# A change to a kernel

A Trainium2 kernel in raw Bass. Each change is traced through the code before it is run; then its result is given, and at the end why.

## The inputs

From the reference program:

~~~python
D_MODEL = 1024
BATCH = 1
SEQ = 512
DEPTH = 1
CHUNK = 64
D_MIX = D_MODEL
D_GMLP = D_MIX // 2
GMLP_GROUPS = 4
GMLP_GROUP_DIM = D_GMLP // GMLP_GROUPS
GMLP_BLOCK = 128
D_SB = D_MIX - D_GMLP
SB_HEADS = 8
SB_HEAD_DIM = D_SB // SB_HEADS
SB_QBLOCK = 128
N_EXPERTS = 64
TOP_K = 8
N_GROUPS = 8
TOPK_GROUPS = 4
D_EXPERT = D_MODEL // 4
D_SHARED = D_EXPERT
ROUTED_SCALE = 2.5
EPS = 1e-6
D_IN = 2 * D_GMLP + 3 * D_SB
kernel_name = 'hybrid_gmlp_stickbreak_moe_block'
_drawn_inputs = setup_inputs
def setup_inputs(seed: int = 0) -> dict:
    key = jax.random.key(seed)
    ks = jax.random.split(key, 24)
    n = lambda k, shape, s: jax.random.normal(k, shape, jnp.float32) * s
    L, D, E, F = DEPTH, D_MODEL, N_EXPERTS, D_EXPERT
    return {
        'x': n(ks[0], (BATCH, SEQ, D), 1.0),
        'c': n(ks[1], (BATCH, D), 1.0),
        'w_ada': n(ks[2], (L, D, 6 * D), 0.5 * D ** -0.5),
        'b_ada': n(ks[3], (L, 6 * D), 0.02),
        'g_pre_mix': 1.0 + n(ks[4], (L, D), 0.02),
        'w_in': n(ks[5], (L, D, D_IN), D ** -0.5),
        'ln_sgu_g': 1.0 + n(ks[6], (L, D_GMLP), 0.02),
        'ln_sgu_b': n(ks[7], (L, D_GMLP), 0.02),
        'w_spatial': n(ks[8], (L, GMLP_GROUPS, GMLP_BLOCK, GMLP_BLOCK), GMLP_BLOCK ** -0.5),
        'b_spatial': 1.0 + n(ks[9], (L, GMLP_GROUPS, GMLP_BLOCK), 0.1),
        'g_branch': 1.0 + n(ks[10], (L, D_MIX), 0.02),
        'w_out': n(ks[11], (L, D_MIX, D), D_MIX ** -0.5),
        'g_post_mix': 1.0 + n(ks[12], (L, D), 0.02),
        'g_pre_ffn': 1.0 + n(ks[13], (L, D), 0.02),
        'w_router': n(ks[14], (L, D, E), D ** -0.5),
        'router_bias': n(ks[15], (L, E), 0.01),
        'w_gate': n(ks[16], (L, E, D, F), D ** -0.5),
        'w_up': n(ks[17], (L, E, D, F), D ** -0.5),
        'w_down': n(ks[18], (L, E, F, D), F ** -0.5),
        'ws_gate': n(ks[19], (L, D, D_SHARED), D ** -0.5),
        'ws_up': n(ks[20], (L, D, D_SHARED), D ** -0.5),
        'ws_down': n(ks[21], (L, D_SHARED, D), D_SHARED ** -0.5),
        'g_post_ffn': 1.0 + n(ks[22], (L, D), 0.02),
    }
def setup_inputs(seed=0):
    import zlib
    import numpy as np
    out = dict(_drawn_inputs(seed))
    spreads = {}
    factors = {'g_pre_mix': 3.143,
     'ln_sgu_g': 6.824,
     'ln_sgu_b': 7.047,
     'g_branch': 4.027,
     'g_post_mix': 3.784,
     'g_post_ffn': 8.0}
    for name, (base, spread) in spreads.items():
        noise = np.random.default_rng([zlib.crc32(name.encode()), seed]).standard_normal(out[name].shape)
        drawn = base * np.exp(spread * noise) if base else spread * noise
        out[name] = __import__('jax').numpy.asarray(drawn.astype(out[name].dtype))
    for name, factor in factors.items():
        out[name] = (out[name] * factor).astype(out[name].dtype)
    return out
~~~

## The kernel

This version passes the check below. Parts that the changes do not touch are left out, as marked.

~~~python
from contextlib import ExitStack
import concourse.bass as bass
from concourse import mybir
F32 = mybir.dt.float32
F32R = mybir.dt.float32r
BF16 = mybir.dt.bfloat16
I32 = mybir.dt.int32
U32 = mybir.dt.uint32
ALU = mybir.AluOpType
ACT = mybir.ActivationFunctionType
AX_X = mybir.AxisListType.X
P = 128
D = 1024
# ... lines 14 to 19 stand in the diff
HD = 64
CHUNK = 64
E = 64
# ... lines 23 to 26 left out
F = 256
KF = F // P
# ... lines 29 to 32 left out
BANK = 512
OVER = TOPK * T // P
# ... lines 35 to 38 left out
def block_kernel(nc, x, c, w_ada, b_ada, g_pre_mix, w_in, ln_sgu_g, ln_sgu_b, w_spatial, b_spatial,
                 g_branch, w_out, g_post_mix, g_pre_ffn, w_router, router_bias, w_gate, w_up,
                 w_down, ws_gate, ws_up, ws_down, g_post_ffn, out):
    with ExitStack() as ctx:
        def sem(name):
            return ctx.enter_context(nc.semaphore(name))
        base = 16512
        def at(name, shape, dt, off):
            return nc.alloc_sbuf_tensor_at(name, shape, dt, offset=base + off)
        KB = 1024
# ... lines 49 to 51 left out
        yall = at("yall", [P, TT, 9, D], F32, 0)
        ada = at("ada", [P, 2, 2, D], F32, 0)
        acc = at("acc", [P, 2, D], F32, 16 * KB)
# ... lines 55 to 64 stand in the diff
        vv = at("vv", [P, TT, 512], F32, 128 * KB)
        wsd = at("wsd", [P, KF, D], F32, 40 * KB)
        ga1 = at("ga1", [P, D], F32, 136 * KB)
        a2 = at("a2", [P, D], F32, 140 * KB)
        wo = at("wo", [P, KD, D], F32, 48 * KB)
        beta = at("beta", [P, 2, 1280], F32, 32 * KB)
        rest = at("rest", [P, 2, 1280], F32, 80 * KB)
        wsgu = at("wsgu", [P, 2, KD, F], F32, 80 * KB)
        xs = at("xs", [P, TT, D], F32, 144 * KB)
# ... lines 74 to 82 stand in the diff
        ysb = at("ysb", [P, D], F32, 172 * KB)
        b2 = at("b2", [P, D], F32, 176 * KB)
        ga2 = at("ga2", [P, D], F32, 180 * KB)
# ... lines 86 to 110 left out
        wsp = at("wsp", [P, GROUPS, P], F32, small0 + 1280)
        wspt = at("wspt", [P, GROUPS, P], F32, small0 + 3328)
# ... lines 113 to 126 left out
        sc_col = small("sc_col", [P, KD], F32)
        a1c = small("a1c", [P, KD], F32)
        b1c = small("b1c", [P, KD], F32)
# ... lines 130 to 132 left out
        gb = small("gb", [P, KD], F32)
        bsp = small("bsp", [P, GROUPS], F32)
        rb = small("rb", [P, E], F32)
        wr = at("wr", [P, KD, E], F32, 36 * KB)
        stat = small("stat", [P, 6, TT], F32)
        var = small("var", [P, 6, TT], F32)
        root = small("root", [P, 6, TT], F32)
        rs = small("rs", [P, 6, TT], F32)
        nt = small("nt", [P, TT], F32)
# ... lines 142 to 169 left out
        ps = ctx.enter_context(nc.psum_tensor("ps", [P, 8 * BANK], F32))
        def bank(b, n=1):
            return ps[:, b * BANK:(b + n) * BANK]
        h_rows = nc.dram_tensor("h_rows", [T, D], F32, kind="Internal").ap()
        y_rows = nc.dram_tensor("y_rows", [9 * T, D], F32, kind="Internal").ap()
        c_in = sem("c_in")
        x_in = [sem(f"x_in{t}") for t in range(TT)]
        vec_in = sem("vec_in")
# ... lines 178 to 184 stand in the diff
        wr_in = sem("wr_in")
        const_ok = sem("const_ok")
        pool_step = sem("pool_step")
# ... lines 188 to 196 left out
        acc_ok = sem("acc_ok")
        mod_mm = sem("mod_mm")
        row_ok = sem("row_ok")
        ab_ok = sem("ab_ok")
        h1_tr = sem("h1_tr")
        h1_act = sem("h1_act")
        h1_dve = sem("h1_dve")
        wsp_tr = sem("wsp_tr")
        wsp_ok = sem("wsp_ok")
        proj_mm = sem("proj_mm")
        proj_ev = sem("proj_ev")
        vmean_ok = sem("vmean_ok")
        vn_ok = sem("vn_ok")
        mixed_mm = sem("mixed_mm")
        og_ok = sem("og_ok")
        og_tr = sem("og_tr")
        og_ev = sem("og_ev")
# ... lines 214 to 220 left out
        o_ev = sem("o_ev")
# ... lines 222 to 227 left out
        h2_out = [sem(f"h2_out{s}") for s in range(2)]
# ... lines 229 to 279 left out
        win_v = w_in.rearrange("(p k) n -> p k n", k=KD)
        wo_v = w_out.rearrange("(k p) n -> p k n", p=P)
        wg_v = w_gate.rearrange("e (p k) f -> e p (k f)", k=KD)
        wu_v = w_up.rearrange("e (p k) f -> e p (k f)", k=KD)
        wd_v = w_down.rearrange("e (p k) n -> e p (k n)", k=KF)
# ... lines 285 to 293 stand in the diff
        AOFF = {j: ZOFF[TT - 1 - j] for j in range(TT)}
        AW = {j: T - P * j for j in range(TT)}
        ST_X, ST_VS, ST_V, ST_G, ST_S, ST_O = range(6)
# ... lines 297 to 299 left out
            return tile[:, bass.ds(slot, 1), piece, c0:c1].rearrange("p s f -> p (s f)")
        def pair_out(ac, A, ct):
            ac.wait_ge(o_mm, 2 * ct + 2)
# ... lines 303 to 309 stand in the diff
            sp.dma_start(c_col[:, :], c.rearrange("(p k) -> p k", k=KD)).then_inc(c_in, 16)
            for t in range(TT):
                sp.dma_start(xs[:, t, :], x[t * P:(t + 1) * P, :]).then_inc(x_in[t], 16)
            for n in range(4 * len(CHUNKS)):
                g, q = CHUNKS[n // 4], n % 4
                if n >= 2:
                    sp.wait_ge(ada_used, n - 1)
                if n == 12:
                    sp.wait_ge(row_ok, 1)
                    sp.dma_start(grow[:, :], g_pre_ffn.partition_broadcast(P)).then_inc(grow_in, 16)
                if n == 20:
                    sp.wait_ge(row_ok, 3)
                    sp.dma_start(grow[:, :], g_post_ffn.partition_broadcast(P)).then_inc(grow_in, 16)
                sp.dma_start(ada[:, n % 2, :, :], ada_v[:, 2 * q:2 * q + 2, g * D:(g + 1) * D])\
# ... lines 324 to 330 stand in the diff
            def load(e, slot, sems, before):
                for p_ in range(3):
                    before(p_)
                    load_piece(e, slot, sems, p_)
            def freed(n):
                sp.wait_ge(hi_ok, n)
                sp.wait_ge(lo_dve, n)
                sp.wait_ge(lo_pool, n)
# ... lines 339 to 341 left out
            for t in range(TT):
                sp.wait_ge(h2_ok, t + 1)
                sp.dma_start(h_rows[t * P:(t + 1) * P, :], h2p[:, t % 2].rearrange("p k q -> p (k q)"))\
                  .then_inc(h2_out[t % 2], 16)
            sp.wait_ge(lg_mm, 1)
            load_piece(1, 1, w_in_sem[1], 1)
            for t in range(TT):
                sp.wait_ge(sdn_ev, t + 1)
                sp.dma_start(y_rows[8 * T + t * P:8 * T + (t + 1) * P, :], ysh[:, t % 2, :])\
                  .then_inc(ysh_out[t % 2], 16)
            load_piece(1, 1, w_in_sem[1], 2)
            with sp.Fori(1, E // 2) as i:
                for s in range(2):
                    load(i * 2 + s, s, w_in_sem[s], lambda p_: freed(i * 6 + (3 * s - 5 + p_)))
            sp.wait_ge(over_ok, 1)
# ... lines 357 to 361 left out
            sp.wait_ge(scattered, n * 16 + 16 * E)
            for t in range(TT):
                if t == 0:
                    sp.wait_ge(ysh_out[0], 16 * TT // 2)
                    sp.wait_ge(ysh_out[1], 16 * TT // 2)
                sp.dma_start(yall[:, t], y_v[t]).then_inc(y_in[t], 16)
            for t in range(TT):
                sp.wait_ge(out_ok, t + 1)
                sp.dma_start(out[t * P:(t + 1) * P, :], xs[:, t, :]).then_inc(out_done, 16)
            sp.wait_ge(out_done, 16 * TT)
        @block.gpsimd
        def _(gp):
            step = [0]
            def then(ins):
                step[0] += 1
                ins.then_inc(pool_step, 1)
                gp.wait_ge(pool_step, step[0])
            last_row, last_routed = gp.to_reg(T - 1), gp.to_reg(TOPK * T - 1)
            def pick(tile, op, fill, pattern, mult, base_=0):
                return gp.affine_select(out=tile, in_=tile, compare_op=op, fill=fill, base=base_,
                                        pattern=pattern, channel_multiplier=mult)
# ... lines 383 to 390 left out
            then(gp.iota(iote[:, :], [[0, 1]], base=0, channel_multiplier=1, allow_small_or_imprecise_dtypes=True))
            pick(ident[:, :], ALU.not_equal, 1.0, [[-1, P]], 1)
            pick(identb[:, :], ALU.not_equal, 1.0, [[-1, P]], 1)
# ... lines 394 to 408 stand in the diff
            ins.then_inc(restart_ok, 1)
            for k in range(0, KD, 4):
# ... lines 411 to 424 left out
            gp.sem_inc(const_ok, 1)
            def gather(b):
                gp.wait_ge(idx_ok, b + 1)
                gp.sem_inc(gather_go, 1)
# ... lines 429 to 431 left out
            def scatter(b):
                gp.wait_ge(y_ok, b + 1)
                gp.wait_ge(idxs_ok, b + 1)
                gp.sem_inc(scatter_go, 1)
# ... lines 436 to 453 left out
            gp.wait_ge(h2_out[0], 16 * TT // 2)
            gp.wait_ge(h2_out[1], 16 * TT // 2)
# ... lines 456 to 472 left out
            gp.sem_inc(fill_ok, 1)
# ... lines 474 to 483 left out
        def _(ac):
            A = nc.scalar.activation
            step = [0]
            def then(ins):
                step[0] += 1
                ins.then_inc(a_step, 1)
                ac.wait_ge(a_step, step[0])
            def load(dst, src):
                ac.dma_start(dst, src).then_inc(vec_in, 16)
# ... lines 493 to 495 left out
            load(wsp[:, :, :], w_spatial.rearrange("g i j -> i g j"))
            with nc.allow_non_contiguous_dma(reason="two short vectors by column"):
                load(gb[:, :], g_branch.rearrange("(k p) -> p k", p=P))
                load(bsp[:, :], b_spatial.rearrange("g i -> i g"))
            load(lng[:, :], ln_sgu_g.partition_broadcast(P))
            load(lnb[:, :], ln_sgu_b.partition_broadcast(P))
            load(ga1[:, :], b_ada[GA1 * D:(GA1 + 1) * D].partition_broadcast(P))
            load(a2[:, :], b_ada[SC2 * D:(SC2 + 1) * D].partition_broadcast(P))
            load(b2[:, :], b_ada[SH2 * D:(SH2 + 1) * D].partition_broadcast(P))
            load(ga2[:, :], b_ada[GA2 * D:(GA2 + 1) * D].partition_broadcast(P))
# ... lines 506 to 508 left out
            A(sc_col[:, :], c_col[:, :], ACT.Silu).then_inc(sc_ok, 1)
            roots = [0]
            def take_root(st, c0=0, c1=TT):
                roots[0] += 1
                ac.wait_ge(var_ok, roots[0])
                A(root[:, st, c0:c1], var[:, st, c0:c1], ACT.Sqrt).then_inc(root_ok, 1)
            for t in range(TT):
                ac.wait_ge(x_in[t], 16)
                ins = A(junk[:, :], xs[:, t, :], ACT.Square, accum_out=stat[:, ST_X, t:t + 1])
# ... lines 518 to 555 stand in the diff
                    if h >= 2:
                        ac.wait_ge(att_tr, h - 1)
                    A(beta[:, h % 2], ps[:, 0:1280], ACT.Sigmoid).then_inc(beta_ok, 1)
                    A(rest[:, h % 2], ps[:, 0:1280], ACT.Sigmoid, scale=-1.0).then_inc(beta_ok, 1)
                if h >= 1:
# ... lines 561 to 564 left out
                    A(at_sb[:, g % 2, :], ps[:, 3 * BANK:3 * BANK + 1280], ACT.Copy).then_inc(a_ok, 1)
                if h >= 3 and h % 2 == 1:
                    pair_out(ac, A, (h - 3) // 2)
            pair_out(ac, A, 3)
            take_root(ST_X)
            def shared_silu(t):
# ... lines 571 to 573 left out
                A(sg[:, :], bank(SH_BANK[t])[:, 0:F], ACT.Silu).then_inc(ssg_ok, 1)
            def shared_evac(t):
# ... lines 576 to 578 left out
                A(sht[:, t % 2], bank(6)[:, 0:F].rearrange("p (k q) -> p k q", k=KF), ACT.Copy)\
                    .then_inc(sat_ev, 1)
            def shared_rows(t):
# ... lines 582 to 584 left out
                A(ysh[:, t % 2, :], bank(4, 2), ACT.Copy).then_inc(sdn_ev, 1)
            def high(b, wslot, rslot, piece, landed):
                ac.wait_ge(*landed)
                A(part(whi, wslot, piece, 0, 2048), raw[:, rslot, piece, :], ACT.Copy).then_inc(hi_ok, 1)
            for t in range(TT):
# ... lines 590 to 596 left out
                A(o_sb[:, t % 2, :], pa, ACT.Copy, scale=rs[:, ST_G, t:t + 1]).then_inc(wo_a, 1)
                ac.wait_ge(wo_o, t + 1)
                A(junk[:, :], o_sb[:, t % 2, :], ACT.Square, accum_out=stat[:, ST_S, t:t + 1]).then_inc(sumsq, 1)
                take_root(ST_S, t, t + 1)
                ac.wait_ge(wo_x, t + 1)
                A(junk[:, :], xs[:, t, :], ACT.Square, accum_out=stat[:, ST_O, t:t + 1]).then_inc(sumsq, 1)
# ... lines 603 to 624 left out
            def silu(b):
                ac.wait_ge(gu_mm, b + 1)
                A(sg[:, :], bank(2)[:, 0:F], ACT.Silu).then_inc(silu_ok, 1)
            def ht_high(b):
                ac.wait_ge(ht_tr, b + 1)
                A(hthi[:, :, :], bank(0, 2).rearrange("p (k q) -> p k q", k=KD), ACT.Copy).then_inc(hthi_ok, 1)
            def y_out(b):
                ac.wait_ge(scattered, b * 16)
                A(ysb[:, :], bank(4, 2), ACT.Copy).then_inc(y_ok, 1)
            def one(b, wslot, rslot, landed, first):
# ... lines 635 to 637 left out
                if first >= 1:
                    if first == 1:
                        ac.wait_ge(gu_mm, b)
                        A(sg[:, :], bank(2)[:, 0:F], ACT.Silu).then_inc(silu_ok, 1)
# ... lines 642 to 651 left out
                if first == 2:
                    A(ysb[:, :], bank(4, 2), ACT.Copy).then_inc(y_ok, 1)
# ... lines 654 to 674 left out
            for t in range(TT):
                ac.wait_ge(ysum_ok, t + 1)
                A(junk[:, :], yall[:, t, 0, :], ACT.Square, accum_out=stat[:, ST_S, t:t + 1]).then_inc(sumsq, 1)
                take_root(ST_S, t, t + 1)
        @block.tensor
        def _(pe):
            mm = pe.matmul
            def transpose(o, i):
                return pe.transpose(o, i, ident[:, :])
            pe.wait_ge(const_ok, 1)
            pe.wait_ge(z_ok, TT)
            def h1_transposes(k):
                for t in range(TT):
                    ins = transpose(bank(k % 6)[:, t * P:(t + 1) * P], z1[:, t, k, :])
                ins.then_inc(h1_tr, 1)
            for k in range(6):
                h1_transposes(k)
            for ch in range(2):
                pe.wait_ge(acc_ok, ch + 1)
                cols = acc[:, ch, :].rearrange("p (q k) -> p k q", k=KD)
                for k in range(KD):
                    ins = mm(ps[:, 6 * BANK + ch * KD + k:6 * BANK + ch * KD + k + 1], cols[:, k, :],
                             ones[:, 0:1], start=True, stop=True)
# ... lines 698 to 711 stand in the diff
                    pe.wait_ge(row_ok, ch - 2)
                for hf in range(2):
# ... lines 714 to 748 stand in the diff
                    pe.wait_ge(beta_ok, 2 * h)
                for t in (3, 2, 0, 1):
                    mm(ps[:, ZOFF[t]:ZOFF[t] + ZW[t]], qt[r0:r0 + HD, ct, t * P:(t + 1) * P],
                       kt[r0:r0 + HD, ct, 0:ZW[t]], start=(t != 0), stop=True, skip_group_check=True)
                for t in (3, 2, 0, 1):
                    o = ZOFF[t] + P * t
                    ins = mm(ps[:, o:o + P], identb[:, :], negmask[:, :], start=False, stop=True,
                             skip_group_check=True)
                ins.then_inc(z_mm, 1)
            def weights_tr(h):
# ... lines 759 to 761 left out
                for t in range(TT):
                    for j in range(t + 1):
                        o = 3 * BANK + AOFF[j] + P * (t - j)
                        i = ZOFF[t] + P * j
                        ins = transpose(ps[:, o:o + P], beta[:, h % 2, i:i + P])
                ins.then_inc(att_tr, 1)
            def values_mm(h):
                r0, ct = HD * (h % 2), h // 2
                pe.wait_ge(a_ok, h + 1)
                if h % 2 == 0 and h >= 2:
                    pe.wait_ge(o_ev, ct)
# ... lines 773 to 777 left out
            def squares_mm(ct):
                pe.wait_ge(o_ev, ct + 1)
                for t in range(TT):
                    ins = mm(ps[:, 7 * BANK + 4 * t + ct:7 * BANK + 4 * t + ct + 1], sq[:, t * P:(t + 1) * P],
# ... lines 782 to 793 left out
            def out_proj(t):
                b0 = (t % 2) * 4
# ... lines 796 to 799 left out
                if t >= 2:
                    pe.wait_ge(h2_ev, t - 1)
# ... lines 802 to 808 stand in the diff
                pe.wait_ge(h2_ok, t + 1)
                for k in range(KD):
                    ins = transpose(ps[:, (t % 2) * 4 * BANK + k * P:(t % 2) * 4 * BANK + (k + 1) * P],
                                    h2p[:, t % 2, k, :])
                ins.then_inc(h2_tr, 1)
            def router(t):
                pe.wait_ge(h2_ev, t + 1)
                for k in range(KD):
                    ins = mm(ps[:, 2 * BANK + t * E:2 * BANK + (t + 1) * E], h2t[:, k, t * P:(t + 1) * P],
# ... lines 818 to 820 left out
            def shared_up(t):
                if t == 3:
                    pe.wait_ge(sact_ok, 1)
                for k in range(KD):
                    ins = mm(bank(SH_BANK[t]), h2t[:, k, t * P:(t + 1) * P], wsgu[:, :, k, :],
# ... lines 826 to 958 left out
        def _(v):
            V = nc.vector
            step = [0]
            def then(ins):
                step[0] += 1
                ins.then_inc(v_step, 1)
                v.wait_ge(v_step, step[0])
            sums = [0]
            vars_ = [0]
            def factor(st, width, c0=0, c1=TT, src=None, wait=True):
                if wait:
                    sums[0] += 1
                    v.wait_ge(sumsq, sums[0])
                vv_, rr, r = var[:, st, c0:c1], root[:, st, c0:c1], rs[:, st, c0:c1]
                V.tensor_scalar(vv_, stat[:, st, c0:c1] if src is None else src, 1.0 / width, EPS,
                                ALU.mult, ALU.add).then_inc(var_ok, 1)
                vars_[0] += 1
                v.wait_ge(root_ok, vars_[0])
                then(V.reciprocal(r, rr))
                then(V.tensor_tensor(nt[:, c0:c1], r, r, ALU.mult))
                then(V.tensor_tensor(nt[:, c0:c1], nt[:, c0:c1], vv_, ALU.mult))
                then(V.tensor_scalar(nt[:, c0:c1], nt[:, c0:c1], -0.5, 1.5, ALU.mult, ALU.add))
                then(V.tensor_tensor(r, r, nt[:, c0:c1], ALU.mult))
            factor(ST_X, D)
            for t in range(TT):
                V.tensor_scalar(z1[:, t].rearrange("p k q -> p q k"),
# ... lines 985 to 1012 stand in the diff
            then(V.scalar_tensor_tensor(out=a1c[:, :], in0=m[:, 0:KD], scalar=1.0, in1=bsc[:, :],
                                        op0=ALU.add, op1=ALU.add))
# ... lines 1015 to 1027 stand in the diff
                    ins = V.scalar_tensor_tensor(out=dst[:, :], in0=bank(6, 2), scalar=1.0, in1=dst[:, :],
                                                 op0=ALU.add, op1=ALU.add)
                else:
                    ins = V.tensor_tensor(dst[:, :], bank(6, 2), dst[:, :], ALU.add)
                if gain:
                    then(ins)
# ... lines 1034 to 1064 stand in the diff
            for h in range(HEADS):
                v.wait_ge(beta_ok, 2 * h + 2)
                then(V.tensor_tensor_scan(rest[:, h % 2, ::-1], rest[:, h % 2, ::-1], restart[:, ::-1], 1.0,
                                          ALU.mult, ALU.max))
                V.tensor_tensor(beta[:, h % 2, 0:1279], beta[:, h % 2, 0:1279], rest[:, h % 2, 1:1280], ALU.mult)\
                    .then_inc(att_ok, 1)
            v.wait_ge(ss_mm, 4)
            then(V.tensor_reduce(stat[:, ST_X, :],
                                 ps[:, 7 * BANK:7 * BANK + 16].rearrange("p (t c) -> p t c", t=TT), AX_X, ALU.add))
            factor(ST_X, DG, wait=False)
            v.sem_inc(rs_sb_ok, 1)
            for t in range(TT):
                o = o_sb[:, t % 2, :]
                pb = ps[:, ((t % 2) * 4 + 2) * BANK:((t % 2) * 4 + 4) * BANK]
                v.wait_ge(wo_a, t + 1)
                V.scalar_tensor_tensor(out=o, in0=pb, scalar=rs[:, ST_X, t:t + 1], in1=o,
                                       op0=ALU.mult, op1=ALU.add).then_inc(wo_o, 1)
                factor(ST_S, D, t, t + 1)
                then(V.scalar_tensor_tensor(out=o, in0=o, scalar=rs[:, ST_S, t:t + 1], in1=ga1[:, :],
                                            op0=ALU.mult, op1=ALU.mult))
                V.tensor_tensor(xs[:, t, :], xs[:, t, :], o, ALU.add).then_inc(wo_x, 1)
                factor(ST_O, D, t, t + 1)
                then(V.scalar_tensor_tensor(out=o, in0=xs[:, t, :], scalar=rs[:, ST_O, t:t + 1], in1=a2[:, :],
                                            op0=ALU.mult, op1=ALU.mult))
                if t >= 2:
                    v.wait_ge(h2_out[t % 2], 16)
                    v.wait_ge(h2_tr, t - 1)
                V.tensor_tensor(h2p[:, t % 2].rearrange("p k q -> p q k"),
                                o.rearrange("p (q k) -> p q k", k=KD),
                                b2[:, :].rearrange("p (q k) -> p q k", k=KD), ALU.add).then_inc(h2_ok, 1)
            def shared_act(t):
# ... lines 1096 to 1098 left out
                V.tensor_tensor(act_s[:, :, :].rearrange("p k q -> p q k"),
                                bank(SH_BANK[t])[:, F:2 * F].rearrange("p (q k) -> p q k", k=KF),
                                sg[:, :].rearrange("p (q k) -> p q k", k=KF), ALU.mult).then_inc(sact_ok, 1)
# ... lines 1102 to 1170 left out
            def over_select():
# ... lines 1172 to 1180 left out
                V.tensor_scalar(jm[:, :], jm[:, :], -float(P), None, ALU.mult).then_inc(selx_ok, 1)
            def over_tables():
                v.wait_ge(over_mm, 1)
                V.tensor_copy(offs[:, :], ps[:, 6 * BANK + 128:6 * BANK + 128 + OVER])
                V.tensor_copy(eid[:, :], ps[0:1, 6 * BANK + 64:6 * BANK + 64 + OVER]).then_inc(over_ok, 1)
# ... lines 1186 to 1190 left out
            def onehot(b):
                src = vtab[:, :, b, :] if isinstance(b, int) else \
# ... lines 1193 to 1198 left out
            def tables(b):
# ... lines 1200 to 1214 left out
                v.sem_inc(idx_ok, 1)
            def low(b, wslot, rslot, piece):
                v.wait_ge(hi_ok, b * 3 + (piece + 1))
                c1 = 2048 - POOL_K * 256
                V.tensor_tensor(part(wlo, wslot, piece, 0, c1), raw[:, rslot, piece, 0:c1],
                                part(whi, wslot, piece, 0, c1).bitcast(F32), ALU.subtract).then_inc(lo_dve, 1)
            def times_up(b):
                v.wait_ge(silu_ok, b + 1)
                V.scalar_tensor_tensor(out=act_s[:, :, :].rearrange("p k q -> p q k"),
                                       in0=sg[:, :].rearrange("p (q k) -> p q k", k=KF), scalar=col(gater, b),
                                       in1=bank(2)[:, F:2 * F].rearrange("p (q k) -> p q k", k=KF),
                                       op0=ALU.mult, op1=ALU.mult).then_inc(act_ok, 1)
            def ht_low(b):
                v.wait_ge(hthi_ok, b + 1)
                V.tensor_tensor(htlo[:, :, :], bank(0, 2).rearrange("p (k q) -> p k q", k=KD),
                                hthi[:, :, :].bitcast(F32), ALU.subtract).then_inc(htlo_ok, 1)
            def acts_split(b):
                v.wait_ge(at_tr, b + 1)
                src = bank(3)[:, 0:F].rearrange("p (k q) -> p k q", k=KF)
                V.tensor_copy(acthi[:, :, :], src).then_inc(acthi_ok, 1)
                v.wait_ge(acthi_ok, b + 1)
                V.tensor_tensor(actlo[:, :, :], src, acthi[:, :, :].bitcast(F32), ALU.subtract).then_inc(actlo_ok, 1)
# ... lines 1237 to 1240 left out
            def one(b, wslot, rslot, first):
# ... lines 1242 to 1248 left out
                low(b, wslot, rslot, 2)
                if first >= 1:
                    acts_split(b - 1)
# ... lines 1252 to 1257 stand in the diff
            shared_act(3)
            one(0, 0, 0, 0)
            over_count()
# ... lines 1261 to 1277 left out
            for t in range(TT):
                v.wait_ge(y_in[t], 16)
                for r in range(1, 9):
                    ins = V.tensor_tensor(yall[:, t, 0, :], yall[:, t, 0, :], yall[:, t, r, :], ALU.add)
# ... lines 1282 to 1285 left out
                V.tensor_tensor(xs[:, t, :], xs[:, t, :], yall[:, t, 0, :], ALU.add).then_inc(out_ok, 1)
# ... lines 1287 to 1306 left out
~~~

## The check

Each version is built for the chip and then run in the instruction-level simulator with its race detector on. The run must end, and the outputs must be finite and agree with the reference within bounds. A version can fail by a data race, a semaphore race, a deadlock, NaN or inf, wrong values, a read of memory that it has not written, or a refusal by the build. The simulator fills memory that was never written with NaN and refuses most reads of bytes that still belong to an earlier tile. The race detector takes semaphore waits and drains, with what follows from them, as order. Queue order serves between TensorE's matmuls and transposes, except in the row-tile case below; on another engine it does not order a compute instruction's write after an earlier compute instruction's read, whatever the distance. It also counts as data races, when nothing orders them, two engines on one PSUM bank and 32-partition quadrant, reads included; two matmuls from different row tiles of one tiling mode into one bank and quadrant; and two Pool instructions in which different Q7 cores both read or both write the same 16 partitions, the cores being counted from each operand's start partition. A wait on an engine's compute instruction covers its earlier compute instructions. Most reads of SBUF or PSUM bytes last written under another tensor's name are refused, padding included.

## Change 1, to the kernel above

~~~diff
--- before.py
+++ after.py
@@ -14,6 +14,7 @@
 T = 512
 TT = T // P
 KD = D // P
+KH = KD // 2
 DG = 512
 GROUPS = 4
 HEADS = 8
@@ -55,10 +56,14 @@
         grow = at("grow", [P, D], F32, 24 * KB)
         lng = at("lng", [P, DG], F32, 28 * KB)
         lnb = at("lnb", [P, DG], F32, 30 * KB)
-        win3 = at("win3", [P, KD, 512], F32, 32 * KB)
-        win012 = at("win012", [P, 3, KD, 512], F32, 48 * KB)
-        h1t = at("h1t", [P, KD, T], F32, 96 * KB)
-        mixt = at("mixt", [P, KD, T], F32, 96 * KB)
+        h1hi = at("h1hi", [P, KD, T], F32R, 32 * KB)
+        h1lo = at("h1lo", [P, KD, T], F32R, 96 * KB)
+        wraw = at("wraw", [P, 2, KH, 512], F32, 48 * KB)
+        wphi = at("wphi", [P, 2, KH, 512], F32R, 64 * KB)
+        wplo = at("wplo", [P, 2, KH, 512], F32R, 80 * KB)
+        h1f = at("h1f", [P, 2, T], F32, 188 * KB)
+        mixg = at("mixg", [P, 4, T], F32, 168 * KB)
+        mixs = at("mixs", [P, 4, T], F32, 96 * KB)
         qt = at("qt", [P, 4, T], F32, 112 * KB)
         kt = at("kt", [P, 4, T], F32, 120 * KB)
         h2t = at("h2t", [P, KD, T], F32, 120 * KB)
@@ -74,9 +79,9 @@
         z1 = at("z1", [P, TT, KD, P], F32, 160 * KB)
         u_sb = at("u_sb", [P, TT, DG], F32, 160 * KB)
         v_sb = at("v_sb", [P, TT, DG], F32, 168 * KB)
-        sq = at("sq", [P, T], F32, 168 * KB)
+        sq = at("sq", [P, T], F32, 104 * KB)
         o_sb = at("o_sb", [P, 2, D], F32, 160 * KB)
-        h2p = at("h2p", [P, 2, KD, P], F32, 168 * KB)
+        h2p = at("h2p", [P, 2, KD, P], F32, 112 * KB)
         hg = at("hg", [P, KD, P], F32, 160 * KB)
         hthi = at("hthi", [P, KD, P], F32R, 164 * KB)
         htlo = at("htlo", [P, KD, P], F32R, 168 * KB)
@@ -178,7 +183,10 @@
         grow_in = sem("grow_in")
         ada_in = [sem(f"ada_in{s}") for s in range(2)]
         ada_used = sem("ada_used")
-        win_in = [sem(f"win_in{i}") for i in range(5)]
+        win_in = [sem(f"win_in{s}") for s in range(2)]
+        wphi_ok = sem("wphi_ok")
+        wplo_dve = sem("wplo_dve")
+        wplo_pool = sem("wplo_pool")
         wo_in = sem("wo_in")
         wsgu_in = sem("wsgu_in")
         wsd_in = sem("wsd_in")
@@ -285,9 +293,8 @@
         y_v = y_rows.rearrange("(r t p) n -> t p r n", r=9, p=P)
         SC1, SH1, GA1, SC2, SH2, GA2 = 1, 0, 2, 4, 3, 5
         CHUNKS = [SC1, SH1, GA1, SC2, SH2, GA2]
-        COLG = [2 * DG, 2 * DG + 512, 2 * DG + 1024, DG, 0]
-        def win_tile(i):
-            return win3 if i == 3 else win012[:, (0 if i == 4 else i)]
+        COLG = [DG, 0, 2 * DG, 2 * DG + 512, 2 * DG + 1024]
+        PIECES = 2 * len(COLG)
         SH_BANK = [3, 0, 1, 3]
         ZOFF = {3: 0, 2: 512, 0: 896, 1: 1024}
         ZW = {t: P * (t + 1) for t in range(TT)}
@@ -303,7 +310,7 @@
             if ct >= 1:
                 ac.wait_ge(ss_mm, ct)
             A(sq[:, :], bank(6), ACT.Square)
-            A(mixt[:, 4 + ct, :], bank(6), ACT.Copy, scale=gb[:, 4 + ct:5 + ct]).then_inc(o_ev, 1)
+            A(mixs[:, ct, :], bank(6), ACT.Copy, scale=gb[:, 4 + ct:5 + ct]).then_inc(o_ev, 1)
         block = ctx.enter_context(nc.Block())
         @block.sync
         def _(sp):
@@ -324,7 +331,7 @@
                   .then_inc(ada_in[n % 2], 16)
             sp.wait_ge(row_ok, 4)
             sp.wait_ge(vn_ok, 1)
-            sp.wait_ge(proj_mm, 20)
+            sp.wait_ge(proj_mm, 4 * PIECES)
             def load_piece(e, slot, sems, p_):
                 sp.dma_start(raw[:, slot, p_, :], (wg_v, wu_v, wd_v)[p_][bass.ds(e, 1)].rearrange("e p f -> p (e f)"))\
                   .then_inc(sems[p_], 16)
@@ -394,15 +401,23 @@
             pick(negmask[:, :], ALU.is_gt, NEG, [[-1, P]], 1)
             then(pick(ustrb[:, :], ALU.is_gt, 0.0, [[1, P]], -1))
             gp.sem_inc(const_ok, 1)
-            for i in range(5):
-                if i == 0:
-                    gp.wait_ge(ada_used, 5)
-                if i == 4:
-                    gp.wait_ge(proj_mm, 4)
-                dst = win_tile(i)
-                gp.dma_start(dst[:, :, :] if i == 3 else dst, win_v[:, :, COLG[i]:COLG[i] + 512])\
-                  .then_inc(win_in[i], 16)
-            gp.wait_ge(proj_mm, 20)
+            for i in range(PIECES + 1):
+                if i < PIECES:
+                    if i == 0:
+                        gp.wait_ge(ada_used, 6)
+                    if i >= 2:
+                        gp.wait_ge(wphi_ok, i - 1)
+                        gp.wait_ge(wplo_dve, i - 1)
+                        gp.wait_ge(wplo_pool, i - 1)
+                    g, h = i // 2, i % 2
+                    gp.dma_start(wraw[:, i % 2], win_v[:, KH * h:KH * (h + 1), COLG[g]:COLG[g] + 512])\
+                      .then_inc(win_in[i % 2], 16)
+                if i >= 1:
+                    j = i - 1
+                    gp.wait_ge(wphi_ok, j + 1)
+                    gp.tensor_tensor(wplo[:, j % 2, KH // 2:], wraw[:, j % 2, KH // 2:],
+                                     wphi[:, j % 2, KH // 2:].bitcast(F32), ALU.subtract).then_inc(wplo_pool, 1)
+            gp.wait_ge(proj_mm, 4 * PIECES)
             then(gp.memset(restart[:, :], 0.0))
             for t in range(TT):
                 ins = gp.memset(restart[:, ZOFF[t] + ZW[t] - 1:ZOFF[t] + ZW[t]], 1.0)
@@ -518,38 +533,63 @@
                 ins.then_inc(sumsq, 1) if t == TT - 1 else then(ins)
             take_root(ST_X)
             ac.wait_ge(ab_ok, 1)
-            for k in range(0, KD, 2):
+            for k in range(KD):
                 ac.wait_ge(h1_tr, k + 1)
-                A(h1t[:, k, :], bank(k % 6), ACT.Identity, bias=b1c[:, k:k + 1], scale=a1c[:, k:k + 1])\
+                if k >= 2:
+                    ac.wait_ge(h1_dve, k - 1)
+                A(h1f[:, k % 2], bank(k % 6), ACT.Identity, bias=b1c[:, k:k + 1], scale=a1c[:, k:k + 1])\
                     .then_inc(h1_act, 1)
-            for n in range(20):
-                ac.wait_ge(proj_mm, n + 1)
-                src = bank(n % 4)
-                if n < 4:
-                    A(qt[:, n, :], src, ACT.Copy, scale=HD ** -0.5).then_inc(proj_ev, 1)
-                elif n < 8:
-                    A(kt[:, n - 4, :], src, ACT.Copy).then_inc(proj_ev, 1)
-                elif n < 12:
-                    A(vv[:, n - 8, :], src, ACT.Copy).then_inc(proj_ev, 1)
-                elif n < 16:
-                    t = n - 12
-                    A(v_sb[:, t, :], src, ACT.Gelu_apprx_tanh, accum_out=stat[:, ST_VS, t:t + 1])\
-                        .then_inc(proj_ev, 1)
-                else:
-                    A(u_sb[:, n - 16, :], src, ACT.Gelu_apprx_tanh).then_inc(proj_ev, 1)
+            def piece_high(i):
+                ac.wait_ge(win_in[i % 2], 16 * (i // 2 + 1))
+                if i >= 2:
+                    ac.wait_ge(proj_mm, 4 * (i - 1))
+                A(wphi[:, i % 2], wraw[:, i % 2], ACT.Copy).then_inc(wphi_ok, 1)
+            def evacuate(g):
+                for m in range(4):
+                    ac.wait_ge(proj_mm, 8 * g + 4 + m + 1)
+                    src = bank(m)
+                    if g == 0:
+                        ins = A(v_sb[:, m, :], src, ACT.Gelu_apprx_tanh, accum_out=stat[:, ST_VS, m:m + 1])
+                    elif g == 1:
+                        ins = A(u_sb[:, m, :], src, ACT.Gelu_apprx_tanh)
+                    elif g == 2:
+                        ins = A(qt[:, m, :], src, ACT.Copy, scale=HD ** -0.5)
+                    elif g == 3:
+                        ins = A(kt[:, m, :], src, ACT.Copy)
+                    else:
+                        ins = A(vv[:, m, :], src, ACT.Copy)
+                    ins.then_inc(proj_ev, 1)
+            def gated_out(k):
+                ac.wait_ge(og_tr, k + 1)
+                A(mixg[:, k, :], bank(4 + k % 2), ACT.Copy, scale=gb[:, k:k + 1]).then_inc(og_ev, 1)
+            piece_high(0)
+            piece_high(1)
+            piece_high(2)
+            evacuate(0)
+            piece_high(3)
+            piece_high(4)
             ac.wait_ge(vmean_ok, 1)
             for t in range(TT):
                 ins = A(junk[:, 0:DG], v_sb[:, t, :], ACT.Square, accum_out=stat[:, ST_V, t:t + 1])
                 ins.then_inc(sumsq, 1) if t == TT - 1 else then(ins)
             take_root(ST_V)
-            ac.wait_ge(og_ok, GROUPS)
+            evacuate(1)
+            piece_high(5)
+            piece_high(6)
+            evacuate(2)
+            piece_high(7)
+            piece_high(8)
+            evacuate(3)
+            gated_out(0)
+            gated_out(1)
+            piece_high(9)
+            gated_out(2)
+            gated_out(3)
             for t in range(TT):
                 ins = A(junk[:, 0:DG], u_sb[:, t, :], ACT.Square, accum_out=stat[:, ST_G, t:t + 1])
                 ins.then_inc(sumsq, 1) if t == TT - 1 else then(ins)
             take_root(ST_G)
-            for k in range(4):
-                ac.wait_ge(og_tr, k + 1)
-                A(mixt[:, k, :], bank(4 + k), ACT.Copy, scale=gb[:, k:k + 1]).then_inc(og_ev, 1)
+            evacuate(4)
             for h in range(HEADS + 1):
                 if h < HEADS:
                     ac.wait_ge(z_mm, h + 1)
@@ -698,14 +738,8 @@
                 ins.then_inc(mod_mm, 1)
             pe.wait_ge(h1_act, 1)
             h1_transposes(6)
-            pe.wait_ge(h1_dve, 1)
+            pe.wait_ge(h1_act, 2)
             h1_transposes(7)
-            pe.wait_ge(h1_act, 4)
-            pe.wait_ge(h1_dve, 4)
-            pe.wait_ge(vec_in, 16 * 13)
-            for g in range(GROUPS):
-                ins = transpose(bank(4)[:, g * P:(g + 1) * P], wsp[:, g, :])
-            ins.then_inc(wsp_tr, 1)
             def modulation_row(ch):
                 pe.wait_ge(acc_ok, ch + 1)
                 if ch > 2:
@@ -714,35 +748,70 @@
                     ins = mm(bank(6 + hf), ones[:, :], acc[:, ch % 2, hf * 512:(hf + 1) * 512],
                              start=True, stop=True)
                 ins.then_inc(mod_mm, 1)
-            for n in range(20):
-                g, m = n // 4, n % 4
-                if m == 0:
-                    pe.wait_ge(win_in[g], 16)
-                    if g >= 2:
-                        modulation_row(g)
-                if n >= 4:
-                    pe.wait_ge(proj_ev, n - 3)
-                w = win_tile(g)
-                for k in range(KD):
-                    wk = w[:, k, :]
-                    if g < 2:
-                        ins = mm(bank(m), wk[:, m * P:(m + 1) * P], h1t[:, k, :], start=(k == 0), stop=(k == KD - 1))
-                    else:
-                        ins = mm(bank(m), h1t[:, k, m * P:(m + 1) * P], wk, start=(k == 0), stop=(k == KD - 1))
-                ins.then_inc(proj_mm, 1)
-            modulation_row(5)
+            def project(i):
+                g, h = i // 2, i % 2
+                pe.wait_ge(wplo_dve, i + 1)
+                pe.wait_ge(wplo_pool, i + 1)
+                if i < 2:
+                    pe.wait_ge(h1_dve, KH * (i + 1))
+                for m in range(4):
+                    if h == 0 and g >= 1:
+                        pe.wait_ge(proj_ev, 4 * (g - 1) + m + 1)
+                    for k in range(KH):
+                        wh, wl = wphi[:, i % 2, k, :], wplo[:, i % 2, k, :]
+                        hh, hl = h1hi[:, KH * h + k, :], h1lo[:, KH * h + k, :]
+                        for n, (w, x_) in enumerate(((wh, hh), (wl, hh), (wh, hl))):
+                            if g in (2, 3):
+                                st, mv = w[:, m * P:(m + 1) * P], x_
+                            else:
+                                st, mv = x_[:, m * P:(m + 1) * P], w
+                            ins = mm(bank(m), st, mv, start=(h == 0 and k == 0 and n == 0),
+                                     stop=(h == 1 and k == KH - 1 and n == 2))
+                    ins.then_inc(proj_mm, 1)
+            def mix(g):
+                if g >= 2:
+                    pe.wait_ge(og_ok, g - 1)
+                mm(bank(4 + g % 2), wspt[:, g, :], v_sb[:, :, g * P:(g + 1) * P], start=True, stop=True)\
+                    .then_inc(mixed_mm, 1)
+            def gated_tr(k):
+                if k >= 2:
+                    pe.wait_ge(og_ev, k - 1)
+                for t in range(TT):
+                    ins = transpose(bank(4 + k % 2)[:, t * P:(t + 1) * P], u_sb[:, t, k * P:(k + 1) * P])
+                ins.then_inc(og_tr, 1)
+            project(0)
+            project(1)
+            pe.wait_ge(h1_act, KD)
+            pe.wait_ge(vec_in, 16 * 13)
+            for g in range(GROUPS):
+                ins = transpose(bank(4)[:, g * P:(g + 1) * P], wsp[:, g, :])
+            ins.then_inc(wsp_tr, 1)
+            project(2)
+            project(3)
+            modulation_row(2)
+            project(4)
+            project(5)
+            modulation_row(3)
             pe.wait_ge(wsp_ok, 1)
             pe.wait_ge(vn_ok, 1)
+            mix(0)
+            mix(1)
+            project(6)
+            mix(2)
+            mix(3)
+            project(7)
+            modulation_row(4)
+            pe.wait_ge(og_ok, GROUPS)
+            gated_tr(0)
+            gated_tr(1)
+            project(8)
+            gated_tr(2)
+            gated_tr(3)
+            project(9)
+            modulation_row(5)
             pe.wait_ge(proj_ev, 20)
-            for g in range(GROUPS):
-                mm(bank(g), wspt[:, g, :], v_sb[:, :, g * P:(g + 1) * P], start=True, stop=True).then_inc(mixed_mm, 1)
+            pe.wait_ge(og_ev, 4)
             pe.wait_ge(row_ok, 4)
-            pe.wait_ge(og_ok, GROUPS)
-            for k in range(4):
-                for t in range(TT):
-                    ins = transpose(bank(4 + k)[:, t * P:(t + 1) * P], u_sb[:, t, k * P:(k + 1) * P])
-                ins.then_inc(og_tr, 1)
-            pe.wait_ge(og_ev, 4)
             def scores_mm(h):
                 r0, ct = HD * (h % 2), h // 2
                 if h >= 1:
@@ -802,7 +871,7 @@
                 for br in range(2):
                     for hf in range(2):
                         for k in range(4):
-                            ins = mm(bank(b0 + 2 * br + hf), mixt[:, 4 * br + k, t * P:(t + 1) * P],
+                            ins = mm(bank(b0 + 2 * br + hf), (mixg, mixs)[br][:, k, t * P:(t + 1) * P],
                                      wo[:, 4 * br + k, hf * 512:(hf + 1) * 512], start=(k == 0), stop=(k == 3))
                 ins.then_inc(wo_mm, 1)
             def h2_transposes(t):
@@ -985,28 +1054,28 @@
                                 xs[:, t, :].rearrange("p (q k) -> p q k", k=KD), rs[:, ST_X, t:t + 1], None,
                                 ALU.mult).then_inc(z_ok, 1)
             v.wait_ge(sc_ok, 1)
-            def weigh(ch):
-                if ch >= 2:
+            def weigh_piece(n):
+                ch, q = n // 4, n % 4
+                if q == 0 and ch >= 2:
                     v.wait_ge(mod_mm, ch - 1)
-                for q in range(4):
-                    n = 4 * ch + q
-                    v.wait_ge(ada_in[n % 2], 16 * (n // 2 + 1))
-                    for r in range(2):
-                        k = 2 * q + r
-                        src = ada[:, n % 2, r, :]
-                        if k == 0:
-                            ins = V.tensor_scalar(acc[:, ch % 2, :], src, sc_col[:, 0:1], None, ALU.mult)
-                        else:
-                            ins = V.scalar_tensor_tensor(out=acc[:, ch % 2, :], in0=src, scalar=sc_col[:, k:k + 1],
-                                                         in1=acc[:, ch % 2, :], op0=ALU.mult, op1=ALU.add)
-                        if r == 0:
-                            then(ins)
-                        else:
-                            ins.then_inc(ada_used, 1)
-                            v.wait_ge(ada_used, n + 1)
-                v.sem_inc(acc_ok, 1)
-            weigh(0)
-            weigh(1)
+                v.wait_ge(ada_in[n % 2], 16 * (n // 2 + 1))
+                for r in range(2):
+                    k = 2 * q + r
+                    src = ada[:, n % 2, r, :]
+                    if k == 0:
+                        ins = V.tensor_scalar(acc[:, ch % 2, :], src, sc_col[:, 0:1], None, ALU.mult)
+                    else:
+                        ins = V.scalar_tensor_tensor(out=acc[:, ch % 2, :], in0=src, scalar=sc_col[:, k:k + 1],
+                                                     in1=acc[:, ch % 2, :], op0=ALU.mult, op1=ALU.add)
+                    if r == 0:
+                        then(ins)
+                    else:
+                        ins.then_inc(ada_used, 1)
+                        v.wait_ge(ada_used, n + 1)
+                if q == 3:
+                    v.sem_inc(acc_ok, 1)
+            for n in range(8):
+                weigh_piece(n)
             v.wait_ge(vec_in, 16 * 13)
             v.wait_ge(mod_mm, 2)
             m = ps[:, 6 * BANK:6 * BANK + 2 * KD]
@@ -1015,13 +1084,17 @@
             then(V.tensor_tensor(a1c[:, :], a1c[:, :], gpm[:, :], ALU.mult))
             V.tensor_tensor(b1c[:, :], m[:, KD:2 * KD], bsh[:, :], ALU.add).then_inc(ab_ok, 1)
             v.wait_ge(ab_ok, 1)
-            for k in range(1, KD, 2):
-                v.wait_ge(h1_tr, k + 1)
-                V.tensor_scalar(h1t[:, k, :], bank(k % 6), a1c[:, k:k + 1], b1c[:, k:k + 1],
-                                ALU.mult, ALU.add).then_inc(h1_dve, 1)
-            v.wait_ge(wsp_tr, 1)
-            then(V.tensor_copy(wspt[:, :, :], bank(4).rearrange("p (g q) -> p g q", g=GROUPS)))
-            V.memset(wspt[CHUNK:P, :, 0:CHUNK], 0.0).then_inc(wsp_ok, 1)
+            def piece_low(i):
+                v.wait_ge(wphi_ok, i + 1)
+                V.tensor_tensor(wplo[:, i % 2, 0:KH // 2], wraw[:, i % 2, 0:KH // 2],
+                                wphi[:, i % 2, 0:KH // 2].bitcast(F32), ALU.subtract).then_inc(wplo_dve, 1)
+            for k in range(KD):
+                v.wait_ge(h1_act, k + 1)
+                then(V.tensor_copy(h1hi[:, k, :], h1f[:, k % 2]))
+                V.tensor_tensor(h1lo[:, k, :], h1f[:, k % 2], h1hi[:, k, :].bitcast(F32), ALU.subtract)\
+                    .then_inc(h1_dve, 1)
+                if k == KH - 1:
+                    piece_low(0)
             def mod_row(ch, dst, gain, plus_one):
                 v.wait_ge(mod_mm, ch + 1)
                 if plus_one:
@@ -1034,31 +1107,48 @@
                     v.wait_ge(grow_in, 16 * gain)
                     ins = V.tensor_tensor(dst[:, :], dst[:, :], grow[:, :], ALU.mult)
                 ins.then_inc(row_ok, 1)
-            weigh(2)
-            mod_row(2, ga1, 1, False)
-            weigh(3)
-            mod_row(3, a2, 2, True)
-            weigh(4)
-            mod_row(4, b2, 0, False)
-            v.wait_ge(proj_ev, 16)
-            then(V.tensor_scalar(nt[:, :], stat[:, ST_VS, :], -1.0 / DG, None, ALU.mult))
-            for t in range(TT):
-                ins = V.tensor_scalar(v_sb[:, t, :], v_sb[:, t, :], nt[:, t:t + 1], None, ALU.add)
-            ins.then_inc(vmean_ok, 1)
-            weigh(5)
-            factor(ST_V, DG)
-            for t in range(TT):
-                then(V.scalar_tensor_tensor(out=v_sb[:, t, :], in0=v_sb[:, t, :], scalar=rs[:, ST_V, t:t + 1],
-                                            in1=lng[:, :], op0=ALU.mult, op1=ALU.mult))
-                ins = V.tensor_tensor(v_sb[:, t, :], v_sb[:, t, :], lnb[:, :], ALU.add)
-                ins.then_inc(vn_ok, 1) if t == TT - 1 else then(ins)
-            mod_row(5, ga2, 3, False)
-            for g in range(GROUPS):
+            def gate(g):
                 v.wait_ge(mixed_mm, g + 1)
                 V.scalar_tensor_tensor(out=u_sb[:, :, g * P:(g + 1) * P],
-                                       in0=bank(g).rearrange("p (t q) -> p t q", t=TT), scalar=bsp[:, g:g + 1],
-                                       in1=u_sb[:, :, g * P:(g + 1) * P], op0=ALU.add, op1=ALU.mult)\
-                    .then_inc(og_ok, 1)
+                                       in0=bank(4 + g % 2).rearrange("p (t q) -> p t q", t=TT),
+                                       scalar=bsp[:, g:g + 1], in1=u_sb[:, :, g * P:(g + 1) * P],
+                                       op0=ALU.add, op1=ALU.mult).then_inc(og_ok, 1)
+            piece_low(1)
+            for i in range(2, PIECES):
+                if i == 5:
+                    mod_row(2, ga1, 1, False)
+                if i == 7:
+                    mod_row(3, a2, 2, True)
+                if i == 9:
+                    mod_row(4, b2, 0, False)
+                if i == 3:
+                    v.wait_ge(proj_ev, 4)
+                    then(V.tensor_scalar(nt[:, :], stat[:, ST_VS, :], -1.0 / DG, None, ALU.mult))
+                    for t in range(TT):
+                        ins = V.tensor_scalar(v_sb[:, t, :], v_sb[:, t, :], nt[:, t:t + 1], None, ALU.add)
+                    ins.then_inc(vmean_ok, 1)
+                if i == 7:
+                    gate(0)
+                    gate(1)
+                if i == 8:
+                    gate(2)
+                    gate(3)
+                piece_low(i)
+                weigh_piece(2 * i + 4)
+                weigh_piece(2 * i + 5)
+                if i == 3:
+                    v.wait_ge(wsp_tr, 1)
+                    then(V.tensor_copy(wspt[:, :, :], bank(4).rearrange("p (g q) -> p g q", g=GROUPS)))
+                    V.memset(wspt[CHUNK:P, :, 0:CHUNK], 0.0).then_inc(wsp_ok, 1)
+                if i == 4:
+                    factor(ST_V, DG)
+                    for t in range(TT):
+                        then(V.scalar_tensor_tensor(out=v_sb[:, t, :], in0=v_sb[:, t, :],
+                                                    scalar=rs[:, ST_V, t:t + 1], in1=lng[:, :],
+                                                    op0=ALU.mult, op1=ALU.mult))
+                        ins = V.tensor_tensor(v_sb[:, t, :], v_sb[:, t, :], lnb[:, :], ALU.add)
+                        ins.then_inc(vn_ok, 1) if t == TT - 1 else then(ins)
+            mod_row(5, ga2, 3, False)
             factor(ST_G, DG)
             v.sem_inc(rs_g_ok, 1)
             v.wait_ge(restart_ok, 1)
@@ -1252,6 +1342,8 @@
                 if first >= 2:
                     rows_of(b - 2)
             onehot(0)
+            for s in range(2):
+                v.wait_ge(h2_out[s], 16 * TT // 2)
             shared_act(2)
             tables(0)
             onehot(1)
~~~

### Trace

1. The diff, hunk by hunk.
   - `KH = KD // 2 = 4` is added.
   - Layout: `h1hi` 32–48 KiB, `wraw` 48–64, `wphi` 64–80, `wplo` 80–96 and `h1lo` 96–112 replace `win3`, `win012` and `h1t`. `h1f` is at 188–192, `mixg` at 168–176, `mixs` at 96–104. `sq` moves to 104 and `h2p` to 112–120.
   - Semaphores: `win_in` shrinks to two; `wphi_ok`, `wplo_dve` and `wplo_pool` are new.
   - `COLG` is reordered and `PIECES = 10`.
   - `pair_out` writes `mixs`.
   - SP waits `proj_mm` 40.
   - Pool streams ten weight half-pieces and computes half of each low part.
   - ACT writes `h1f` for all eight k, then runs `piece_high`, `evacuate` and `gated_out` in a fixed sequence.
   - PE gets `project`, `mix` and `gated_tr`, using banks 0–3 and 4–5, with modulation rows in 6–7.
   - `out_proj` reads `mixg` and `mixs`.
   - DVE splits `weigh` into `weigh_piece`, splits `h1f` into high and low, adds `piece_low`, and interleaves gating and normalisation.
   - DVE later waits on `h2_out` before the expert phase.

2. Layout facts. `[P, 8, 512]` F32 is 8*512*4 = 16 KiB, so `h1hi` ends at 48 KiB and `h1lo` runs from 96 to 112. Each of `wraw`, `wphi` and `wplo` is 2*4*512*4 = 16 KiB. None of these overlaps `ada` (0–16), `acc` (16–24), `grow`, `lng` or `lnb` (24–32). `h1f` is 4 KiB; its neighbours at 188 KiB are in lines left out. Does `mixg` overwrite live `v_sb`? `gated_out(0)` waits `og_tr` 1, which PE issues after every `mix`, so the matmul reads of `v_sb` are over. That closes.

3. New operands. `wphi` and `wplo` are F32R in SBUF; the Pool subtraction has SBUF operands only, so the Trainium skill's ban on PSUM for GpSimd is not touched. The matmul operands are F32R on both sides. Nothing illegal is visible.

4. Counts of `proj_mm`. `project(i)` increments once per m, so four per piece and 40 in all, equal to `4 * PIECES`. `evacuate(g)` waits 8g+4+m+1: for g=0, m=0 that is 5, the first count of piece 1; for g=4, m=3 it is 40. These agree.

5. Weight streaming on Pool. Trip i=0 waits `ada_used` 6 and starts the DMA of piece 0 into slot 0. Trip i=1 starts piece 1 into slot 1, then waits `wphi_ok` 1. Trip i=2 waits `wphi_ok`, `wplo_dve` and `wplo_pool` at 1 before reusing slot 0. `ada_used` reaches 8 from the eight `weigh_piece` calls ahead of the h1 work, so the first DMAs do start. For piece 0 everything then hangs on the first `wphi_ok`, which only `piece_high` increments.

6. PE start. `h1_transposes(0..5)` need only constants and `z_ok`. The column sums give `mod_mm` 2, so DVE can compute `a1c` and `b1c` and raise `ab_ok`. Transposes 6 and 7 wait `h1_act` 1 and 2, covering the reads of banks 0 and 1 by k=0 and k=1. `h1_tr` therefore reaches 8 without further help.

7. Does `project(0)` overwrite banks 0 and 1 while k=6 and k=7 still sit there? It waits `h1_dve` 4 only, but also `wplo_dve` 1, hence `wphi_ok` 1. On ACT, `piece_high(0)` stands after the whole h1 loop, and the completion it signals covers the earlier reads. The banks are protected, but that makes the place of `piece_high(0)` decisive.

8. ACT's h1 loop by hand. The lines are `ac.wait_ge(h1_tr, k + 1)`, then for k ≥ 2 `ac.wait_ge(h1_dve, k - 1)`, then the activation into `h1f[:, k % 2]` with `h1_act` incremented. Trips 0 and 1 need no `h1_dve`. Trip 2 needs 1, trip 3 needs 2, trip 4 needs 3, trip 5 needs 4, trip 6 needs 5, trip 7 needs 6. The call `piece_high(0)` comes after trip 7.

9. DVE's h1 loop by hand. Trip k waits `h1_act` k+1, copies to `h1hi`, waits on its own step, then subtracts into `h1lo` and increments `h1_dve`. After trips 0 to 3, `h1_dve` is 4. At k = 3 = KH-1 the loop calls `piece_low(0)`, whose first line is `v.wait_ge(wphi_ok, i + 1)`, that is `wphi_ok` ≥ 1. Trip 4, which would bring `h1_dve` to 5, comes after that wait.

10. Can both proceed? ACT finishes trip 5 with `h1_dve` 4 and stops at trip 6 waiting for 5. DVE stands in `piece_low(0)` waiting for `wphi_ok` 1. The only printed incrementer is `piece_high` on ACT, behind trips 6 and 7. The two-slot `h1f` lets ACT run only two trips ahead: it reaches k=5, needing two more. Each engine obeys its own wait in program order, so neither side can move. Pool is blocked too at i=1 on `wphi_ok` 1, PE at `project(0)` on `wplo_dve` 1, and SP fills at most the free `ada` slots. Nothing outside the cycle supplies either count.

11. Could a race be met before that? `h1f` slot reuse is ordered by `h1_dve`; `h1hi` is read after `then`; the two `wraw` DMAs write untouched bytes. Bank 0 and 1 reuse is covered by step 6. Nothing in the printed lines fails earlier.

12. Remaining places. `h2p` at 112 lies on `qt`, whose last readers on PE precede `wo_mm`. `mixs` and `sq` lie on `h1lo`, which is last read in `project(9)`, ahead of `o_mm` on PE. The `h2_out` waits added on DVE ask for 32 each, matching two stores per slot. These are never reached.

13. Weighing: the cycle between ACT trip 6 (`h1_dve` ≥ 5) and DVE's `piece_low(0)` (`wphi_ok` ≥ 1) holds on every schedule, since it rests on program order and counts alone. The version is forecast to stop there with all engines waiting.

Verdict before the run: it deadlocks (chance of passing: 2 in 100).

### Result

The version deadlocked.

~~~text
DeadlockException: Deadlock detected!
simulate(): machine quiescent with 18 timeline(s) still parked — deadlock:
  core 0 I-1306: parked on SemWait { wait: SyncWait { sync_type: semaphore, id: 113, ant_name: Some("wplo_dve"), wait_mode: sem_ge_imm, wait_value: Some(1), wait_reg: None }, receive_overhead_ns: 12 }
  core 0 I-190: parked on SemWait { wait: SyncWait { sync_type: semaphore, id: 109, ant_name: Some("ada_used"), wait_mode: sem_ge_imm, wait_value: Some(9), wait_reg: None }, receive_overhead_ns: 0 }
  core 0 I-2971: parked on SemWait { wait: SyncWait { sync_type: semaphore, id: 112, ant_name: Some("wphi_ok"), wait_mode: sem_ge_imm, wait_value: Some(1), wait_reg: None }, receive_overhead_ns: 7 }
  core 0 I-412: parked on SemWait { wait: SyncWait { sync_type: semaphore, id: 112, ant_name: Some("wphi_ok"), wait_mode: sem_ge_imm, wait_value: Some(1), wait_reg: None }, receive_overhead_ns: 35 }
[cut]
~~~

## Trying a fix

Step 10 found it: the waits on wphi_ok 1 and wplo_dve 1 hang on its cycle, and SP's ada_used 9 is n = 10. The same slip recurs: weigh_piece(12) and weigh_piece(20) precede mod_row(2) and mod_row(4), whose row_ok 1 and 3 SP awaits before sending those pieces.

~~~diff
--- before.py
+++ after.py
@@ -1094,6 +1094,5 @@
                 V.tensor_tensor(h1lo[:, k, :], h1f[:, k % 2], h1hi[:, k, :].bitcast(F32), ALU.subtract)\
                     .then_inc(h1_dve, 1)
-                if k == KH - 1:
-                    piece_low(0)
+            piece_low(0)
             def mod_row(ch, dst, gain, plus_one):
                 v.wait_ge(mod_mm, ch + 1)
@@ -1116,9 +1115,9 @@
             piece_low(1)
             for i in range(2, PIECES):
-                if i == 5:
+                if i == 4:
                     mod_row(2, ga1, 1, False)
                 if i == 7:
                     mod_row(3, a2, 2, True)
-                if i == 9:
+                if i == 8:
                     mod_row(4, b2, 0, False)
                 if i == 3:
~~~

DVE now finishes all eight h1 trips before wphi_ok. At i = 4, mod_row(2) needs project(3) and acc_ok 3, both fed by i = 3; at i = 8, mod_row(4) needs project(7) and acc_ok 5, fed by i = 7. No new wait closes a cycle in the printed order. The remaining risk is a hidden layout or race fault, such as h1f's neighbours at 188 KiB. Chance of passing: 82 in 100.

The patched version passed the check.

The run confirms that the patched lines clear the cycle and that the check passes; it was not run on a chip. No run tested the two moved `mod_row` calls alone; that they came too late for SP's waits as written rests on the printed waits on `row_ok` and `ada_in`. The patch cures the fault. It loses no early start for the low part of piece 0: `piece_high(0)` follows ACT's trip 7, which needs `h1_dve` 6, so `wphi_ok` 1 could not come before DVE's trips 4 and 5. With `piece_low(0)` after all eight trips, `project(0)`'s `pe.wait_ge(h1_dve, KH * (i + 1))` now asks for less than `wplo_dve` 1 implies.

## Why change 1 failed

The rule that decides it comes from the code: each engine waits in program order, so a count whose increment stands behind the blocked wait never comes. A chip would hang too; the Trainium skill's page "Debugging Trainium Hangs" names unsatisfiable waits as a cause.

Before the change, `h1t` held every k in its own place. Both h1 loops waited only on `h1_tr`, with no slot to win back from the other engine and no weight piece inside. Each `mod_row` also ran before the next `weigh`, so the loads gated by `row_ok` could be issued before DVE asked for them.

The trace in hindsight. Steps 8 to 10 decided it, and they hold. SP's wait agrees with the eight pieces weighed. ACT's own wait is not among the printed lines, so that half rests on the code. The trace omitted the two later cycles on `row_ok`, at loads 12 and 20, although both waits stand in printed lines. Step 7 saw that the place of `piece_high(0)` also guards banks 0 and 1. The patched version leaves that call where it was, so this guard stays.

To carry over. When per-piece work is interleaved into a loop on one engine, check that the producer of its semaphore issues it before its own ring-slot waits need later trips of that loop. Do the same for every load gate, such as `row_ok`, whose increment moved later.
